# A change to a kernel

A Trainium2 kernel in Tile. Each change is traced through the code before it is run; then its result is given, and at the end why.

## The inputs

From the reference program:

~~~python
D_MODEL = 1024
BATCH = 1
SEQ = 512
DEPTH = 1
D_MIX = D_MODEL
D_NSA = D_MIX // 2
D_CONV = D_MIX - D_NSA
HEAD_DIM = 64
N_HEADS = D_NSA // HEAD_DIM
N_KV = 2
REP = N_HEADS // N_KV
KV_W = N_KV * HEAD_DIM
N_GATES = 3 * N_HEADS
D_IN = D_NSA + 6 * KV_W + N_GATES + 3 * D_CONV
L_CMP = 32
S_CMP = 16
L_SLC = 64
N_SEL = 16
WINDOW = 512
Q_BLOCK = 128
CMP_HIDDEN = 256
CONV_W = 3
D_FF = 2816
N_BUCKETS = 32
MAX_DIST = 128
RMS_EPS = 1e-6
NEG = -1e30
FORCE_BONUS = 1e4
kernel_name = "hybrid_nsa_shortconv_convffn_block"
_drawn_inputs = setup_inputs
def setup_inputs(seed: int = 0) -> dict:
    key = jax.random.key(seed)
    ks = jax.random.split(key, 20)
    def nrm(k, shape, scale):
        return jax.random.normal(k, shape, jnp.float32) * scale
    return {
        'x': nrm(ks[0], (BATCH, SEQ, D_MODEL), 1.0),
        'norm_mix_pre': 1.0 + nrm(ks[1], (DEPTH, D_MODEL), 0.05),
        'norm_mix_post': 1.0 + nrm(ks[2], (DEPTH, D_MODEL), 0.05),
        'norm_ffn_pre': 1.0 + nrm(ks[3], (DEPTH, D_MODEL), 0.05),
        'norm_ffn_post': 1.0 + nrm(ks[4], (DEPTH, D_MODEL), 0.05),
        'w_in': nrm(ks[5], (DEPTH, D_MODEL, D_IN), D_MODEL ** -0.5),
        'pe_cmp_k': nrm(ks[6], (DEPTH, L_CMP, HEAD_DIM), 0.5),
        'pe_cmp_v': nrm(ks[7], (DEPTH, L_CMP, HEAD_DIM), 0.5),
        'w_cmp_k1': nrm(ks[8], (DEPTH, L_CMP * HEAD_DIM, CMP_HIDDEN), (L_CMP * HEAD_DIM) ** -0.5),
        'w_cmp_k2': nrm(ks[9], (DEPTH, CMP_HIDDEN, HEAD_DIM), CMP_HIDDEN ** -0.5),
        'w_cmp_v1': nrm(ks[10], (DEPTH, L_CMP * HEAD_DIM, CMP_HIDDEN), (L_CMP * HEAD_DIM) ** -0.5),
        'w_cmp_v2': nrm(ks[11], (DEPTH, CMP_HIDDEN, HEAD_DIM), CMP_HIDDEN ** -0.5),
        'rel_bias': nrm(ks[12], (N_HEADS, N_BUCKETS), 0.5),
        'conv_mix_w': nrm(ks[13], (DEPTH, CONV_W, D_CONV), CONV_W ** -0.5),
        'w_out': nrm(ks[14], (DEPTH, D_MIX, D_MODEL), D_MIX ** -0.5),
        'w_ffn_up': nrm(ks[15], (DEPTH, D_MODEL, 2 * D_FF), D_MODEL ** -0.5),
        'ffn_conv_w': nrm(ks[16], (DEPTH, CONV_W, 2 * D_FF), CONV_W ** -0.5),
        'w_ffn_down': nrm(ks[17], (DEPTH, D_FF, D_MODEL), D_FF ** -0.5),
    }
def setup_inputs(seed=0):
    import zlib
    import numpy as np
    out = dict(_drawn_inputs(seed))
    spreads = {}
    factors = {'pe_cmp_k': 3.597}
    for name, (base, spread) in spreads.items():
        noise = np.random.default_rng([zlib.crc32(name.encode()), seed]).standard_normal(out[name].shape)
        drawn = base * np.exp(spread * noise) if base else spread * noise
        out[name] = jnp.asarray(drawn.astype(out[name].dtype))
    for name, factor in factors.items():
        out[name] = (out[name] * factor).astype(out[name].dtype)
    return out
~~~

## The kernel

This version passes the check below.

~~~python
import math
from contextlib import ExitStack
from itertools import chain
import numpy as np
import concourse.bass as bass
import concourse.tile as tile
from concourse import mybir
from concourse._compat import with_exitstack
from concourse.masks import make_identity
F32 = mybir.dt.float32
F32R = mybir.dt.float32r
AF = mybir.ActivationFunctionType
ALU = mybir.AluOpType
AX = mybir.AxisListType
S = 512
D = 1024
P = 128
NT = S // P
KT = D // P
HD = 64
NH = 8
NG = 2
NB = 32
NCMP = 31
DFF = 2816
NF = DFF // P
EPS = 1e-6
BIG = 1e30
TRV, OLD, PTAP = 3, 1, ()
CB = lambda m, s, p: s
CS = lambda n, i, g, bs: i > 0 and g == 1 and bs[0] == 0
FEXP, FIN = 1.0, 0.5
NWARM, NB1, PRB = 13, 3, 3
LOADS = "T0 w T1 T2 w T3 T4 T5 w T6 T7", "x0 x1 v x2 x3 s0", "s1"
POOL_LO = {f"c1_{c}" for c in range(0, 8, 2)} | {"v1"}
T_TILES = 20
def f32(ap):
    return ap.bitcast(F32)
class Stream:
    def __init__(self, nc, raw, ring, items, loads=3, splits=2):
        self.nc, self.raw, self.ring, self.items = nc, raw, ring, items
        self.loads, self.splits = loads, splits
        self.raws, self.tiles = [], []
        self.at = 0
        self.pool_lo = set()
        self.other = {}
    def _load(self):
        n = len(self.raws)
        src, cols, name = self.items[n][:3]
        t = self.raw.tile([P, 1024], F32, tag="raw", name=f"raw_{name}")
        self.nc.sync.dma_start(t[:, :cols], src)
        self.raws.append(t)
    def _split(self):
        n = len(self.tiles)
        _, cols, name = self.items[n][:3]
        pool, tag, bufs = self.other.get(name, (self.ring, "ring", None))
        t = pool.tile([P, 2, 1024], F32R, tag=tag, bufs=bufs, name=f"w_{name}")
        self.nc.scalar.activation(t[:, 0, :cols], self.raws[n][:, :cols], AF.Copy)
        eng = self.nc.gpsimd if name in self.pool_lo else self.nc.vector
        eng.tensor_tensor(t[:, 1, :cols], self.raws[n][:, :cols], f32(t[:, 0, :cols]),
                                     op=ALU.subtract)
        self.tiles.append(t)
    def ahead(self, splits, loads):
        last = len(self.items)
        while len(self.tiles) < min(self.at + splits, last):
            while len(self.raws) <= len(self.tiles):
                self._load()
            self._split()
        while len(self.raws) < min(self.at + loads, last):
            self._load()
    def next(self, ahead=None):
        ahead = self.splits if ahead is None else ahead
        self.ahead(1, 1)
        t = self.tiles[self.at]
        self.at += 1
        self.ahead(ahead, ahead + self.loads)
        return t
@with_exitstack
def block_kernel(ctx: ExitStack, tc: tile.TileContext, a, out):
    nc = tc.nc
    MM = nc.tensor.matmul
    act = nc.scalar.activation
    const = ctx.enter_context(tc.tile_pool(name="const", bufs=1))
    rawp = ctx.enter_context(tc.tile_pool(name="rawp", bufs=3))
    ringp = ctx.enter_context(tc.tile_pool(name="ringp", bufs=4))
    hpool = ctx.enter_context(tc.tile_pool(name="hpool", bufs=1))
    ps = ctx.enter_context(tc.tile_pool(name="ps", bufs=1, space=bass.MemoryType.PSUM))
    dram = ctx.enter_context(tc.tile_pool(name="dram", bufs=1, space=bass.MemoryType.DRAM))
    def bank(tag, bufs, name):
        return ps.tile([P, 512], F32, tag=tag, bufs=bufs, name=name)
    mm_bank = lambda name: bank("mm", 3, name)
    sc_bank = lambda name: bank("sc", 2, name)
    pt_bank = lambda name: bank("pt", 2, name)
    o_bank = lambda name: bank("o", 1, name)
    def split(hi, lo, src):
        act(hi, src, AF.Copy)
        nc.vector.tensor_tensor(lo, src, f32(hi), op=ALU.subtract)
    VK = [0, 2, 5, KT]
    items = [(a["w_v"][:, 280 * VK[n]:280 * VK[n + 1]], 280 * (VK[n + 1] - VK[n]), f"v{n}") for n in range(3)]
    wt = lambda n, name: (a["w_t"][n].rearrange("p k c -> p (k c)"), 1024, name)
    c1 = lambda c: (a["w_c1"][c].rearrange("p l c -> p (l c)"), 1024, f"c1_{c}")
    items += [wt(2, "k0"), wt(3, "k1"), wt(4, "q0"), wt(5, "q1"), wt(0, "c0"), wt(1, "c1")]
    items += [c1(0), c1(1), wt(6, "q2"), c1(2), c1(3), wt(7, "q3")] + [c1(c) for c in range(4, 8)]
    items += [wt(n, f"t{n}") for n in range(8, T_TILES)]
    OK = [4, 5, 6, 7, 0, 1, 2, 3]
    items += [(a["w_o"][k * P:(k + 1) * P, :], 1024, f"o{k}") for k in OK]
    UP = [m + h * NF for m in range(NF) for h in range(2)]
    items += [(a["w_u"][m].rearrange("p k c -> p (k c)"), 1024, f"u{m}") for m in UP]
    items += [(a["w_d"][f * P:(f + 1) * P, :], 1024, f"d{f}") for f in range(NF)]
    W = Stream(nc, rawp, ringp, items)
    W.pool_lo |= POOL_LO
    def mm3(dst, wh, wl, xh, xl, first, last):
        MM(dst, wh, xh, start=first, stop=False)
        MM(dst, wh, xl, start=False, stop=False)
        MM(dst, wl, xh, start=False, stop=last)
    opool_cm = tc.tile_pool(name="opool", bufs=2)
    opool = opool_cm.__enter__()
    ph1_cm = tc.tile_pool(name="ph1", bufs=1)
    ph1 = ph1_cm.__enter__()
    def r16(name, dt=F32):
        return ph1.tile([P, 4096], dt, tag="r16", bufs=3, name=name)
    def t2(name):
        return ph1.tile([P, 520], F32, tag="t2", bufs=3, name=name)
    startup = tc.manual_schedule()
    startup.__enter__()
    first = const.tile([P, 1], F32, name="first")
    nc.vector.memset(first, 0.0)
    act(first, first, AF.Exp)
    gT = const.tile([P, KT], F32, name="gT")
    nc.sync.dma_start(gT, a["g_mix_pre"])
    xT = r16("xT").rearrange("p (k s) -> p k s", k=KT)
    xt = r16("xt").rearrange("p (t d) -> p t d", t=NT)
    oh = t2("oh")
    relT = const.tile([NB, NH], F32, name="relT")
    nc.sync.dma_start(oh[:NB, :S], a["onehot"])
    nc.sync.dma_start(relT, a["relT"])
    zero = ph1.tile([P, S], F32R, tag="pth", bufs=2, name="zero")
    nc.vector.memset(f32(zero), 0.0)
    wu = mm_bank("wu")
    for n in range(NWARM):
        MM(wu, zero[:, :P], zero, start=n == 0, stop=n == NWARM - 1)
    vec = t2("vec")
    vbig = ph1.tile([NH, P], F32, tag="gz", bufs=1, name="vbig")
    nc.gpsimd.memset(vbig, BIG)
    vd = dram.tile([NH, 640], F32, name="vd")
    vrows = [dram.tile([P, 4 * 640], F32, name=f"vrows{n}") for n in range(2)]
    def load(what):
        if what == "w":
            W.ahead(0, len(W.raws) + 1)
        elif what == "v":
            nc.sync.dma_start(vd[:, :S], vec[:NH, :S])
            nc.sync.dma_start(vd[:, S:], vbig)
        elif what[0] == "s":
            n = int(what[1])
            nc.sync.dma_start(vrows[n], bass.AP(tensor=vd.tensor, offset=vd.offset + n * 4 * 640,
                                                ap=[[0, P], [1, 4 * 640]]))
        elif what[0] == "T":
            k = int(what[1])
            nc.sync.dma_start(xT[:, k, :], a["xT"][k * P:(k + 1) * P, :])
        else:
            t = int(what[1])
            nc.sync.dma_start(xt[:, t, :], a["x"][t * P:(t + 1) * P, :])
    for what in LOADS[0].split():
        load(what)
    mhalf = const.tile([P, 1], F32, name="mhalf")
    nc.gpsimd.memset(mhalf, -0.5)
    ident = const.tile([P, P], F32, name="ident")
    make_identity(nc, ident)
    zc = [ph1.tile([P, NH, 32], F32, name=f"zc{n}") for n in range(2)]
    bd = ph1.tile([P, 2, 4, P], F32R, name="bd")
    for z in zc:
        nc.gpsimd.memset(z, 0.0)
    nc.gpsimd.memset(f32(bd), 0.0)
    G = const.tile([P, NT, 24], F32, name="G")
    KC = const.tile([P, 2, NG, 32], F32R, name="KC")
    VC = const.tile([P, NG, 2, HD], F32R, name="VC")
    def rstd_of(sa, sb, name):
        r = const.tile([P, 1], F32, tag="rstd", bufs=4, name=name)
        if sb is None:
            nc.gpsimd.tensor_scalar(r, sa, 1.0, EPS, op0=ALU.mult, op1=ALU.add)
        else:
            nc.gpsimd.tensor_scalar(r, sa, sb, EPS, op0=ALU.add, op1=ALU.add)
        nc.gpsimd.tensor_tensor(r, r, mhalf, op=ALU.pow)
        return r
    def stat(name):
        return const.tile([P, 2], F32, tag="stat", bufs=8, name=name)
    hT = hpool.tile([P, 2, KT, S], F32R, name="hT", tag="hT")
    def transposes(t, q, src, name):
        tr = pt_bank(f"tr_{name}_{t}_{q}")
        for k in range(4):
            nc.tensor.transpose(tr[:, k * P:(k + 1) * P],
                                src[:, (4 * q + k) * P:(4 * q + k + 1) * P], ident)
        return tr.rearrange("p (k c) -> p k c", k=4)
    def split_turned(dst, t, q, tr):
        split(dst[:, 0, 4 * q:4 * q + 4, t * P:(t + 1) * P], dst[:, 1, 4 * q:4 * q + 4, t * P:(t + 1) * P], tr)
    def transposed(dst, t, src, name):
        for q in range(2):
            split_turned(dst, t, q, transposes(t, q, src, name))
    V2 = ph1.tile([P, NT, 2, NG, 2, HD], F32R, name="V2")
    R = const.tile([P, 2, NT], F32, name="R")
    Rb = ph1.tile([P, S], F32, name="Rb")
    ones = ph1.tile([P, P], F32, tag="ptl", bufs=2, name="ones")
    nc.gpsimd.memset(ones, 1.0)
    pvs = [o_bank("pv0"), sc_bank("pv1"), sc_bank("pv2"), pt_bank("pv3")]
    wv = []
    for k in range(KT):
        act(hT[:, 0, k, :], xT[:, k, :], AF.Copy, scale=gT[:, k:k + 1])
        nc.vector.scalar_tensor_tensor(hT[:, 1, k, :], xT[:, k, :], gT[:, k:k + 1], f32(hT[:, 0, k, :]),
                                       op0=ALU.mult, op1=ALU.subtract)
        if k == NB1:
            pb = mm_bank("pb")
            MM(pb[:NH, :], relT, oh[:NB, :S], start=True, stop=True)
            act(vec[:NH, :S], pb[:NH, :], AF.Copy, scale=-1.0)
            for what in LOADS[1].split():
                load(what)
        if k == 6:
            W.ahead(1, 1)
        if k in VK:
            wv.append(W.next(0))
        w, kk = wv[-1], k - VK[len(wv) - 1]
        mv = w[:, :, kk * 280:kk * 280 + 280]
        for t in range(NT):
            pv, tok = pvs[t][:, :280], slice(t * P, (t + 1) * P)
            MM(pv, hT[:, 0, k, tok], mv[:, 0], start=k == 0, stop=False)
            MM(pv, hT[:, 1, k, tok], mv[:, 0], start=False, stop=False)
            MM(pv, hT[:, 0, k, tok], mv[:, 1], start=False, stop=k == KT - 1)
    dgs = ph1.tile([P, S], F32, tag="pth", bufs=2, name="dgs")
    for what in LOADS[2].split():
        load(what)
    def square1(t):
        ss = stat(f"ss_{t}")
        act(xt[:, t, :], xt[:, t, :], AF.Square, scale=1.0 / 32.0, accum_out=ss[:, 0:1])
        nc.gpsimd.tensor_scalar(ss[:, 0:1], ss[:, 0:1], 1.0, EPS, op0=ALU.mult, op1=ALU.add)
        nc.gpsimd.tensor_tensor(R[:, 0, t:t + 1], ss[:, 0:1], mhalf, op=ALU.pow)
        nc.vector.tensor_scalar(dgs[:, t * P:(t + 1) * P], ident, R[:, 0, t:t + 1], None, op0=ALU.mult)
    def proj_steps(p, w, k0=0, k1=KT):
        for k in range(k0, k1):
            c = slice(k * P, (k + 1) * P)
            mm3(p, w[:, 0, c], w[:, 1, c], hT[:, 0, k, :], hT[:, 1, k, :], k == 0, k == KT - 1)
            yield
    def proj(name, ahead=None):
        p = mm_bank(f"pp_{name}")
        for _ in proj_steps(p, W.next(ahead)):
            pass
        return p
    W.ahead(2, 3)
    for t in range(NT):
        square1(t)
    W.ahead(3, 3)
    pk = [proj("k0", 0), proj("k1", 0)]
    pq = pt_bank("pp_q0")
    wq = W.next(0)
    W.ahead(1, 2)
    for _ in proj_steps(pq, wq, 0, PRB):
        pass
    prb = mm_bank("prb")
    MM(prb, ones, dgs, start=True, stop=True)
    act(Rb, prb, AF.Copy)
    for _ in proj_steps(pq, wq, PRB, KT):
        pass
    nc.vector.tensor_scalar(R[:, 1], R[:, 0], -1.0, None, op0=ALU.mult)
    U = r16("U").rearrange("p (h u) -> p h u", h=NH)
    for n, v in enumerate(vrows):
        nc.sync.dma_start(U[:, 4 * n:4 * n + 4, :], bass.AP(tensor=v.tensor, offset=v.offset + P - 1,
                                                            ap=[[4 * 640 - 1, P], [640, 4], [1, S]]))
    def v_out(t):
        pv = pvs[t]
        r = R[:, 0, t:t + 1]
        src = pv[:, :256].rearrange("p (b d) -> p b d", d=HD)
        v2 = V2[:, t].rearrange("p b g s d -> p (b g) s d")
        act(v2[:, :, 0, :], src, AF.Copy, scale=r)
        nc.vector.scalar_tensor_tensor(v2[:, :, 1, :], src, r, f32(v2[:, :, 0, :]), op0=ALU.mult, op1=ALU.subtract)
        e = const.tile([P, 24], F32, tag="ge", bufs=2, name=f"ge_{t}")
        act(e, pv[:, 256:280], AF.Exp, scale=R[:, 1, t:t + 1])
        nc.vector.tensor_scalar(e, e, 1.0, None, op0=ALU.add)
        nc.vector.reciprocal(G[:, t, :], e)
    startup.__exit__(None, None, None)
    convw = const.tile([P, 4, 3], F32, name="convw")
    ffnw = const.tile([P, 2 * NF, 3], F32, name="ffnw")
    peT = const.tile([P, 2, 16], F32, name="peT")
    nc.sync.dma_start(peT, a["pe"])
    nc.sync.dma_start(convw, a["conv_w"])
    nc.sync.dma_start(ffnw, a["ffn_w"])
    rmask = const.tile([P, 1], F32, name="rmask")
    nc.gpsimd.memset(rmask, 1.0)
    nc.gpsimd.memset(rmask[:NCMP], 0.0)
    def normed(p, name):
        t = t2(name)[:, :S]
        nc.vector.tensor_tensor(t, p, Rb, op=ALU.mult)
        return t
    KK = r16("KK", F32R).rearrange("p (g s j b c) -> p g s j b c", g=NG, s=2, j=NT, b=2)
    for b in range(2):
        t = normed(pk[b], f"kt{b}")
        for g in range(NG):
            own = slice(g * HD, (g + 1) * HD)
            oth = slice((1 - g) * HD, (2 - g) * HD)
            src = t[own, :].rearrange("p (j c) -> p j c", j=NT)
            split(KK[own, g, 0, :, b, :], KK[own, g, 1, :, b, :], src)
            nc.sync.dma_start(f32(KK[oth, g, :, :, b, :]), f32(KK[own, g, :, :, b, :]))
    for t in range(NT):
        v_out(t)
    Q2 = r16("Q2", F32R).rearrange("p (h t) -> p h t", h=NH)
    def queries(qa, p):
        p = normed(p, f"qt{qa}")
        for e in range(2):
            own = slice(e * HD, (e + 1) * HD)
            oth = slice((1 - e) * HD, (2 - e) * HD)
            h = 2 * qa + e
            act(Q2[own, h, :], p[own, :], AF.Copy, scale=-0.125)
            nc.vector.scalar_tensor_tensor(Q2[oth, h, :], p[own, :], -0.125, f32(Q2[own, h, :]),
                                           op0=ALU.mult, op1=ALU.subtract)
    queries(0, pq)
    queries(1, proj("q1"))
    X = opool.tile([P, 16, 2, 2, NG, 32], F32R, tag="o16", name="X")
    nc.vector.memset(f32(X[:, :, :, :, :, NCMP:]), 0.0)
    def blocks(kv, p):
        p = normed(p, f"ct{kv}")
        for lh in range(2):
            x32 = ph1.tile([P, 8, NG, 32], F32, tag="t2", bufs=3, name=f"x32_{kv}_{lh}")
            for lp in range(2):
                for g in range(NG):
                    src = p[g * HD:(g + 1) * HD, :]
                    v = bass.AP(tensor=src.tensor, offset=src.offset + lp + 16 * lh,
                                ap=[src.ap[0], [2, 8], [16, NCMP]])
                    pev = peT[lp * HD:(lp + 1) * HD, kv, lh * 8:lh * 8 + 8]
                    nc.vector.tensor_tensor(
                        x32[lp * HD:(lp + 1) * HD, :, g, :NCMP], v,
                        pev[:, :, None].to_broadcast([HD, 8, NCMP]), op=ALU.add)
            ls = slice(lh * 8, lh * 8 + 8)
            split(X[:, ls, kv, 0, :, :NCMP], X[:, ls, kv, 1, :, :NCMP], x32[:, :, :, :NCMP])
    phs = {}
    def hidden_steps(c):
        if c == 0:
            phs[0] = mm_bank("ph")
        w = W.next()
        for l in range(2):
            l2 = 2 * c + l
            for kv in range(2):
                xs = X[:, l2, kv].rearrange("p s g n -> p (s g n)")
                for s in range(2):
                    cc = slice(l * 512 + kv * 256, l * 512 + kv * 256 + 256)
                    MM(phs[0][:, kv * 256:kv * 256 + 256], xs, w[:, s, cc],
                       start=l2 == 0 and kv == 0 and s == 0, stop=l2 == 15 and kv == 1 and s == 1)
            yield
    def second_layer():
        w2 = ph1.tile([P, 2, 2, HD], F32, tag="gz", bufs=1, name="w2")
        nc.sync.dma_start(w2, a["w_c2"])
        ph = phs[0]
        g1 = t2("g1")
        act(g1[:HD, :S], ph[HD:, :], AF.Copy)
        nc.vector.tensor_tensor(g1[:HD, :S], ph[:HD, :], g1[:HD, :S], op=ALU.add)
        act(g1[:HD, :S], g1[:HD, :S], AF.Gelu_apprx_tanh)
        pg = pt_bank("pg")
        for n in range(4):
            nc.tensor.transpose(pg[:, n * HD:(n + 1) * HD], g1[:HD, n * P:(n + 1) * P], ident[:HD, :HD])
        GT = ph1.tile([P, 2, HD], F32, tag="t2", bufs=3, name="GT")
        GV = ph1.tile([P, 2, NG, 4, 32], F32, tag="t2", bufs=3, name="GV")
        pgv = pg[:, :256].rearrange("p (v f c) -> p v f c", v=2, f=2)
        nc.vector.tensor_copy(GT, pgv[:, 0])
        for g in range(NG):
            nc.vector.tensor_copy(GV[:, :, g], pgv[:, 1, :, None, 32 * g:32 * g + 32].to_broadcast([P, 2, 4, 32]))
        pc = pt_bank("pc")
        for hf in range(2):
            MM(pc[:HD, :HD], w2[:, hf, 0, :], GT[:, hf, :], start=hf == 0, stop=hf == 1)
        split(KC[:HD, 0], KC[:HD, 1], pc[:HD, :HD].rearrange("p (g n) -> p g n", g=NG))
        nc.sync.dma_start(f32(KC[HD:]), f32(KC[:HD]))
        for g in range(NG):
            pvc = pt_bank(f"pvc{g}")
            for hf in range(2):
                MM(pvc[:, :HD], GV[:, hf, g].rearrange("p r n -> p (r n)"), w2[:, hf, 1, :],
                   start=hf == 0, stop=hf == 1)
            split(VC[:, g, 0, :], VC[:, g, 1, :], pvc[:, :HD])
    def pre_steps():
        for kv in range(2):
            p = mm_bank(f"pp_c{kv}")
            yield from proj_steps(p, W.next())
            blocks(kv, p)
        yield from hidden_steps(0)
        yield from hidden_steps(1)
        for qa in (2, 3):
            p = mm_bank(f"pp_q{qa}")
            yield from proj_steps(p, W.next())
            queries(qa, p)
            if qa == 2:
                yield from hidden_steps(2)
                yield from hidden_steps(3)
        for c in range(4, 8):
            yield from hidden_steps(c)
        second_layer()
        yield
    oTc = opool.tile([P, 2, 4, S], F32R, tag="o16", name="oTc")
    oTn = opool.tile([P, 2, 4, S], F32R, tag="o16", name="oTn")
    def conv_steps():
        for c in range(4):
            pcg = mm_bank(f"pcg{c}")
            yield from proj_steps(pcg, W.next())
            z = t2(f"cz{c}")
            nc.vector.tensor_tensor(z[:, 2:S + 2], pcg, Rb, op=ALU.mult)
            nc.gpsimd.memset(z[:, :2], 0.0)
            pxt = mm_bank(f"pxt{c}")
            yield from proj_steps(pxt, W.next())
            nc.vector.tensor_tensor(z[:, 2:S + 2], pxt, z[:, 2:S + 2], op=ALU.mult)
            nc.gpsimd.tensor_tensor(z[:, 2:S + 2], z[:, 2:S + 2], Rb, op=ALU.mult)
            t = t2(f"ct{c}")
            nc.gpsimd.tensor_scalar(t[:, :S], z[:, 2:S + 2], convw[:, c, 2:3], 1.0, op0=ALU.mult, op1=ALU.mult)
            for tap in (1, 0):
                (nc.gpsimd if tap in PTAP else nc.vector).scalar_tensor_tensor(t[:, :S], z[:, tap:S + tap], convw[:, c, tap:tap + 1], t[:, :S],
                                               op0=ALU.mult, op1=ALU.add)
            nc.gpsimd.tensor_tensor(t[:, :S], t[:, :S], Rb, op=ALU.mult)
            pbg = mm_bank(f"pbg{c}")
            yield from proj_steps(pbg, W.next())
            nc.vector.tensor_tensor(t[:, :S], pbg, t[:, :S], op=ALU.mult)
            split(oTc[:, 0, c, :], oTc[:, 1, c, :], t[:, :S])
    filler = chain(pre_steps(), conv_steps())
    def fill(n):
        for _ in range(n):
            next(filler, None)
    zs = {}
    pcs = {}
    def compressed_scores(i, h0, h1):
        if i not in pcs:
            pcs[i] = CB(mm_bank, sc_bank, pt_bank)(f"pcs{i}")
        pcv = pcs[i].rearrange("p (h s n) -> p h s n", h=NH, s=2)
        for h in range(h0, h1):
            MM(pcv[:, h], Q2[:, h, i * P:(i + 1) * P], KC[:, :, h // 4, :],
               start=True, stop=True)
    def compressed_softmax(i):
        nv = 8 * i + 7
        z = zs[i] = zc[i % 2]
        if i < 2:
            nc.gpsimd.memset(z[:, :, nv:], 0.0)
        pcv = pcs[i].rearrange("p (h s n) -> p h s n", h=NH, s=2)
        zv = z[:, :, :nv]
        u0 = 384 - P * i + 31
        uv = U[:, :, u0:u0 + 16 * (nv - 1) + 1:16]
        nc.vector.tensor_tensor(zv, pcv[:, :, 0, :nv], uv, op=ALU.add)
        nc.vector.tensor_tensor(zv, pcv[:, :, 1, :nv], zv, op=ALU.add)
        m = const.tile([P, NH], F32, tag="cm", bufs=2, name=f"cm{i}")
        nc.vector.tensor_reduce(m, zv, axis=AX.X, op=ALU.min)
        nc.vector.tensor_tensor(zv, zv, m[:, :, None].to_broadcast([P, NH, nv]), op=ALU.subtract)
        act(zv, zv, AF.Exp, scale=-1.0)
        sm = const.tile([P, NH], F32, tag="csm", bufs=2, name=f"csm{i}")
        nc.vector.tensor_reduce(sm, zv, axis=AX.X, op=ALU.add)
        nc.vector.reciprocal(sm, sm)
        gv = G[:, i, :].rearrange("p (h b) -> p h b", b=3)[:, :, 0]
        nc.vector.tensor_tensor(sm, sm, gv, op=ALU.mult)
        if i == 0:
            nc.vector.tensor_scalar(sm, sm, rmask, None, op0=ALU.mult)
        nc.vector.tensor_tensor(zv, zv, sm[:, :, None].to_broadcast([P, NH, nv]), op=ALU.mult)
    class Part:
        def __init__(self, i, g, bs):
            self.i, self.g, self.bs, self.n = i, g, bs, f"{i}{g}{bs[0]}"
            self.p, self.nk = {}, P * (i + 1)
            nb = len(bs)
            self.sums = const.tile([P, 4, nb], F32, tag=f"sums{nb}", bufs=2, name=f"sums{self.n}")
            self.mins = const.tile([P, 4, nb], F32, tag=f"mins{nb}", bufs=2, name=f"mins{self.n}")
        def score(self, r):
            i, g, nk = self.i, self.g, self.nk
            h = 4 * g + r
            q = Q2[:, h, i * P:(i + 1) * P]
            sc = sc_bank(f"sc{self.n}{r}")
            p = self.p[r] = ph1.tile([P, S], F32, tag="P", bufs=8, name=f"P{self.n}{r}")
            n = nk * len(self.bs)
            for s in range(2):
                k = KK[:, g, s, :i + 1, self.bs[0], :] if i else KK[:, g, s, 0].rearrange("p b c -> p (b c)")
                MM(sc[:, :n], q, k, start=s == 0, stop=s == 1)
            for b in range(len(self.bs)):
                v = p[:, b * nk:(b + 1) * nk]
                m = self.mins[:, r, b:b + 1]
                nc.vector.tensor_tensor_reduce(v, sc[:, b * nk:(b + 1) * nk], U[:, h, 384 - P * i:S], 1.0, 3e38,
                                               ALU.add, ALU.min, m)
                act(v, v, AF.Exp, bias=m, scale=-1.0, accum_out=self.sums[:, r, b:b + 1])
        def scale(self, r0=0, r1=4):
            i, g, nk, bs = self.i, self.g, self.nk, self.bs
            sums = self.sums[:, r0:r1]
            nc.vector.reciprocal(sums, sums)
            gv = G[:, i, 12 * g:12 * g + 12].rearrange("p (r b) -> p r b", b=3)
            nc.vector.tensor_tensor(sums, sums, gv[:, r0:r1, 1 + bs[0]:2 + bs[-1]], op=ALU.mult)
            for r in range(r0, r1):
                for b in range(len(bs)):
                    v = self.p[r][:, b * nk:(b + 1) * nk]
                    nc.gpsimd.tensor_scalar(v, v, self.sums[:, r, b:b + 1], 1.0, op0=ALU.mult, op1=ALU.mult)
        def chunks(self):
            return [(b, j) for b in range(len(self.bs)) for j in range(self.i + 1)]
        def turn(self, b, j):
            tr = pt_bank(f"tr{self.n}{b}{j}")
            c0 = b * self.nk + j * P
            for r in range(4):
                nc.tensor.transpose(tr[:, r * P:(r + 1) * P], self.p[r][:, c0:c0 + P], ident)
            pth = ph1.tile([P, S], F32R, tag="pth", bufs=2, name=f"pth{self.n}{b}{j}")
            ptl = ph1.tile([P, S], F32R, tag="ptl", bufs=2, name=f"ptl{self.n}{b}{j}")
            split(pth, ptl, tr)
            return pth, ptl
        def pv(self, o, b, j, pt, first, last):
            v = V2[:, j, self.bs[b], self.g].rearrange("p s d -> p (s d)")
            MM(o, v, pt[0], start=first, stop=False)
            MM(o, v, pt[1], start=False, stop=last)
    def compressed_turn(i, g):
        tr = pt_bank(f"trc{i}{g}")
        nc.tensor.transpose(tr[:, :P], zs[i][:, 4 * g:4 * g + 4, :].rearrange("p r n -> p (r n)"), ident)
        zt = ph1.tile([P, 2, P], F32R, tag="gz", bufs=1, name=f"zt{i}{g}")
        split(zt[:, 0, :], zt[:, 1, :], tr[:, :P])
        for r in range(4):
            rows = slice(32 * r, 32 * r + 32)
            nc.sync.dma_start(f32(bd[rows, :, r, :]), f32(zt[rows]))
    def compressed_pv(o, g):
        vc = VC[:, g].rearrange("p s d -> p (s d)")
        for s in range(2):
            MM(o, vc, bd[:, s].rearrange("p r c -> p (r c)"), start=False, stop=s == 1)
    def finish(o, i, g):
        tok = slice(i * P, (i + 1) * P)
        t = t2(f"olo{i}{g}")
        act(t[:HD, :S], o[HD:, :], AF.Copy)
        ov = o[:HD, :].rearrange("p (k e c) -> p k e c", e=2, c=P)
        tv = t[:HD, :S].rearrange("p (k e c) -> p k e c", e=2, c=P)
        f = ph1.tile([P, 2, P], F32, tag="gz", bufs=1, name=f"fin{i}{g}")
        for e in range(2):
            nc.vector.tensor_tensor(f[e * HD:(e + 1) * HD], ov[:, :, e, :], tv[:, :, e, :], op=ALU.add)
        split(oTn[:, 0, 2 * g:2 * g + 2, tok], oTn[:, 1, 2 * g:2 * g + 2, tok], f)
    parts = []
    for i in range(NT - 1, -1, -1):
        for g in range(NG):
            parts += [(i, g, (0, 1))] if i == 0 else [(i, g, (0,)), (i, g, (1,))]
    nsteps = len(parts)
    PRE1, PRE2 = 8 * 4 + 2 * 4, 8 + 1
    cur = Part(*parts[0])
    for r in range(4):
        cur.score(r)
        if r % 2:
            cur.scale(r - 1, r + 1)
    o = None
    done = 0
    for n, (i, g, bs) in enumerate(parts):
        nxt = Part(*parts[n + 1]) if n + 1 < nsteps else None
        first, last = bs[0] == 0, bs[-1] == 1
        if n < 2:
            want = (PRE1, PRE1 + PRE2)[n]
        else:
            want = PRE1 + PRE2 + int(96 * ((n - 1) / (nsteps - 2)) ** FEXP)
        inner = int((want - done) * FIN) if n != 1 else 0
        fill(want - done - inner)
        done = want
        if n == 1:
            compressed_scores(i, 0, NH)
            compressed_softmax(i)
        if first:
            o = o_bank(f"o{i}{g}")
        if OLD and last and g == 1 and i:
            compressed_scores(i - 1, 0, NH)
            compressed_softmax(i - 1)
        todo = cur.chunks()
        pend = None
        for m in range(max(4, len(todo))):
            if nxt and m < 4:
                nxt.score(m)
                if not OLD and CS(n, i, g, bs):
                    compressed_scores(i - 1, 2 * m, 2 * m + 2)
                    if m == 3:
                        compressed_softmax(i - 1)
                if m % 2:
                    nxt.scale(m - 1, m + 1)
            if m < len(todo):
                pt = cur.turn(*todo[m])
                if m == 0 and (first if n > 1 else last):
                    compressed_turn(i, g)
            else:
                pt = None
            fill(inner * (m + 1) // 4 - inner * m // 4 if m < 4 else 0)
            if pend:
                cur.pv(o, *pend[0], pend[1], first and pend[0] == todo[0], False)
            pend = (todo[m], pt) if pt else None
        if pend:
            cur.pv(o, *pend[0], pend[1], first and pend[0] == todo[0], False)
        if last:
            compressed_pv(o, g)
            finish(o, i, g)
        cur = nxt
    fill(1000)
    ph1_cm.__exit__(None, None, None)
    late = ctx.enter_context(tc.tile_pool(name="late", bufs=1, reuse_waits="tile", side="right"))
    x1 = late.tile([P, NT, D], F32, name="x1")
    h2T = hpool.tile([P, 2, KT, S], F32R, tag="hT", name="h2T")
    LAST_O, LAST = 4, 3
    def token_major(w_tiles, ys, acts, on_half, on_tile, order):
        for t in range(NT):
            for hf in range(2):
                for w, k in zip(w_tiles, order):
                    one(ys[t, hf], acts, w, k, t, hf, False, k == order[-1])
                on_half(t, hf)
            on_tile(t)
    def one(y, acts, w, k, t, hf, first, last):
        oh_, ol_ = acts(k, t)
        cs = slice(hf * 512, (hf + 1) * 512)
        MM(y, oh_, w[:, 0, cs], start=first, stop=False)
        MM(y, ol_, w[:, 0, cs], start=False, stop=False)
        MM(y, oh_, w[:, 1, cs], start=False, stop=last)
    with tc.tile_pool(name="ph2", bufs=1, reuse_waits="tile") as ph2:
        g1t = ph2.tile([P, D], F32, name="g1t")
        g2t = ph2.tile([P, D], F32, name="g2t")
        nc.sync.dma_start(g1t, a["g_mix_post"].broadcast_to([P, D]))
        nc.sync.dma_start(g2t, a["g_ffn_pre"].broadcast_to([P, D]))
        nc.sync.dma_start(x1, a["x"].rearrange("(t p) d -> p t d", p=P))
        for k in OK[-LAST_O:]:
            W.other[f"o{k}"] = (ph2, "wl", LAST_O)
        def oacts(k, t):
            o_ = oTn if k < 4 else oTc
            tok = slice(t * P, (t + 1) * P)
            return o_[:, 0, k % 4, tok], o_[:, 1, k % 4, tok]
        banks = {(0, 0): pt_bank, (0, 1): pt_bank, (1, 0): mm_bank, (1, 1): mm_bank,
                 (2, 0): mm_bank, (2, 1): o_bank, (3, 0): sc_bank, (3, 1): sc_bank}
        sweep = [(1, 0), (1, 1), (2, 0), (3, 0), (3, 1), (0, 0), (0, 1), (2, 1)]
        ys = {th: banks[th](f"y{th[0]}{th[1]}") for th in sweep}
        for n, k in enumerate(OK[:-LAST_O]):
            w = W.next()
            for th in sweep:
                one(ys[th], oacts, w, k, *th, n == 0, False)
        ssq, tts = {}, {}
        def half_done(t, hf):
            if hf == 0:
                ssq[t] = stat(f"ssy{t}")
                tts[t] = ph2.tile([P, D], F32, tag="tt", bufs=3, name=f"tt{t}")
            cs = slice(hf * 512, (hf + 1) * 512)
            junk = ph2.tile([P, S], F32, tag="junk", bufs=2, name=f"jk{t}{hf}")
            act(junk, ys[t, hf], AF.Square, scale=1.0 / 32.0, accum_out=ssq[t][:, hf:hf + 1])
            nc.vector.tensor_tensor(tts[t][:, cs], ys[t, hf], g1t[:, cs], op=ALU.mult)
            if TRV == 0 and hf == 0 and t >= 2:
                transposed(h2T, t - 2, tts[t - 2], "h2")
            if TRV == 1 and hf == 1 and t in (1, 2):
                transposed(h2T, t - 1, tts[t - 1], "h2")
            if TRV == 2 and hf == 0 and t in (2, 3):
                transposed(h2T, t - 2, tts[t - 2], "h2")
        def tile_done(t):
            r = rstd_of(ssq[t][:, 0:1], ssq[t][:, 1:2], f"rsy{t}")
            s2 = stat(f"ss2_{t}")
            for hf in range(2):
                cs = slice(hf * 512, (hf + 1) * 512)
                nc.vector.scalar_tensor_tensor(x1[:, t, cs], tts[t][:, cs], r, x1[:, t, cs],
                                               op0=ALU.mult, op1=ALU.add)
                act(tts[t][:, cs], x1[:, t, cs], AF.Square, scale=1.0 / 32.0, accum_out=s2[:, hf:hf + 1])
            if TRV == 3 and t in (1, 2):
                transposed(h2T, t - 1, tts[t - 1], "h2")
            r = rstd_of(s2[:, 0:1], s2[:, 1:2], f"rs2_{t}")
            nc.vector.scalar_tensor_tensor(tts[t], x1[:, t, :], r, g2t, op0=ALU.mult, op1=ALU.mult)
        W.ahead(LAST_O + 2, LAST_O + 3)
        wl = [W.next(2) for _ in range(LAST_O)]
        token_major(wl, ys, oacts, half_done, tile_done, OK[-LAST_O:])
        def up_mm(pu, w, cols):
            for k in range(KT):
                c = slice(k * P, (k + 1) * P)
                mm3(pu[:, cols], w[:, 0, c], w[:, 1, c], h2T[:, 0, k, cols], h2T[:, 1, k, cols],
                    k == 0, k == KT - 1)
        early = []
        W.ahead(3, 6)
        for n in range(3):
            w = W.next(3 - n)
            pu = mm_bank(f"pu{n}")
            up_mm(pu, w, slice(0, 256))
            early.append((w, pu))
            if n:
                transposed(h2T, n + 1, tts[n + 1], "h2")
        for w, pu in early:
            up_mm(pu, w, slice(256, 512))
    opool_cm.__exit__(None, None, None)
    ph3 = ctx.enter_context(tc.tile_pool(name="ph3", bufs=1, reuse_waits="tile"))
    aT = ph3.tile([P, NF, 2, S], F32R, name="aT")
    def cv(name):
        return ph3.tile([P, S], F32, tag="cv", bufs=6, name=name)
    def up_conv(m, pu):
        t = cv(f"cv{m}")
        act(t, pu, AF.Copy, scale=ffnw[:, m, 2:3])
        nc.vector.scalar_tensor_tensor(t[:, 1:], pu[:, :S - 1], ffnw[:, m, 1:2], t[:, 1:], op0=ALU.mult, op1=ALU.add)
        nc.vector.scalar_tensor_tensor(t[:, 2:], pu[:, :S - 2], ffnw[:, m, 0:1], t[:, 2:], op0=ALU.mult, op1=ALU.add)
        return t
    ts = {}
    for n, m in enumerate(UP):
        if n < len(early):
            pu = early[n][1]
        else:
            w = W.next()
            pu = mm_bank(f"pu{n}")
            up_mm(pu, w, slice(0, S))
        ts[m] = up_conv(m, pu)
        if m >= NF:
            f = m - NF
            tg, tu = ts[f], ts[m]
            act(tg, tg, AF.Gelu_apprx_tanh)
            nc.vector.tensor_tensor(tg, tg, tu, op=ALU.mult)
            split(aT[:, f, 0, :], aT[:, f, 1, :], tg)
    def dacts(f, t):
        tok = slice(t * P, (t + 1) * P)
        return aT[:, f, 0, tok], aT[:, f, 1, tok]
    banks = {(0, 0): pt_bank, (0, 1): pt_bank, (1, 0): o_bank, (1, 1): sc_bank,
             (2, 0): sc_bank, (2, 1): mm_bank, (3, 0): mm_bank, (3, 1): mm_bank}
    ys = {th: banks[th](f"z{th[0]}{th[1]}") for th in banks}
    for f in range(NF - LAST):
        w = W.next()
        for th in banks:
            one(ys[th], dacts, w, f, *th, f == 0, False)
    gpo = ph3.tile([P, D], F32, name="gpo")
    nc.sync.dma_start(gpo, a["g_ffn_post"].broadcast_to([P, D]))
    fin = {}
    def half_done(t, hf):
        if hf == 0:
            fin[t] = stat(f"ssz{t}")
        junk, tt = cv(f"jz{t}{hf}"), cv(f"tz{t}{hf}")
        act(junk, ys[t, hf], AF.Square, scale=1.0 / 32.0, accum_out=fin[t][:, hf:hf + 1])
        nc.vector.tensor_tensor(tt, ys[t, hf], gpo[:, hf * 512:(hf + 1) * 512], op=ALU.mult)
        fin[t, hf] = tt
    def tile_done(t):
        r = rstd_of(fin[t][:, 0:1], fin[t][:, 1:2], f"rsz{t}")
        for hf in range(2):
            cs = slice(hf * 512, (hf + 1) * 512)
            nc.vector.scalar_tensor_tensor(fin[t, hf], fin[t, hf], r, x1[:, t, cs], op0=ALU.mult, op1=ALU.add)
            nc.sync.dma_start(out[t * P:(t + 1) * P, cs], fin[t, hf])
    wl = [W.next(1) for _ in range(LAST)]
    token_major(wl, ys, dacts, half_done, tile_done, list(range(NF - LAST, NF)))
def _bucket_onehot():
    d = np.arange(S)
    df = np.maximum(d, 1).astype(np.float32)
    large = 16 + (np.log(df / np.float32(16)) / np.float32(math.log(8.0)) * np.float32(16)).astype(np.int32)
    bucket = np.where(d < 16, d, np.minimum(large, NB - 1))
    m = np.zeros((NB, S), np.float32)
    m[bucket, S - 1 - d] = 1.0
    return m
def _layout(i):
    w = i["w_in"][0]
    def cols(c0, n=P):
        return w[:, c0:c0 + n].reshape(KT, P, n).transpose(1, 0, 2)
    order = [512, 640, 768, 1024] + [P * q for q in range(4)]
    for c in range(4):
        order += [1816 + P * c, 2328 + P * c, 1304 + P * c]
    w_v = np.concatenate([cols(896), cols(1152, 152)], axis=2).reshape(P, KT * 280)
    c1 = np.stack([i["w_cmp_k1"][0].reshape(16, P, 256), i["w_cmp_v1"][0].reshape(16, P, 256)], axis=2)
    c2 = np.stack([i["w_cmp_k2"][0].reshape(2, P, HD), i["w_cmp_v2"][0].reshape(2, P, HD)], axis=2)
    pe = np.stack([i["pe_cmp_k"][0].reshape(16, P).T, i["pe_cmp_v"][0].reshape(16, P).T], axis=1)
    arrays = {
        "x": i["x"][0],
        "xT": i["x"][0].T,
        "g_mix_pre": i["norm_mix_pre"][0].reshape(KT, P).T, "g_mix_post": i["norm_mix_post"],
        "g_ffn_pre": i["norm_ffn_pre"], "g_ffn_post": i["norm_ffn_post"],
        "w_t": np.stack([cols(c) for c in order]),
        "w_v": w_v,
        "w_c1": c1.reshape(8, 2, P, 512).transpose(0, 2, 1, 3),
        "w_c2": c2.transpose(1, 0, 2, 3),
        "pe": pe,
        "relT": i["rel_bias"].T,
        "onehot": _bucket_onehot(),
        "conv_w": i["conv_mix_w"][0].reshape(3, 4, P).transpose(2, 1, 0),
        "ffn_w": i["ffn_conv_w"][0].reshape(3, 2 * NF, P).transpose(2, 1, 0),
        "w_o": i["w_out"][0],
        "w_u": i["w_ffn_up"][0].reshape(KT, P, 2 * NF, P).transpose(2, 1, 0, 3),
        "w_d": i["w_ffn_down"][0],
    }
    return {k: np.ascontiguousarray(v) for k, v in arrays.items()}
def kernel(**inputs):
    import concourse.bacc as bacc
    from concourse.bass_utils import run_bass_kernel_spmd
    arrays = _layout({k: np.asarray(v) for k, v in inputs.items()})
    nc = bacc.Bacc("TRN2", target_bir_lowering=False, num_devices=1)
    a = {k: nc.dram_tensor(f"in_{k}", v.shape, mybir.dt.from_np(v.dtype), kind="ExternalInput").ap()
         for k, v in arrays.items()}
    out = nc.dram_tensor("out_0", (S, D), F32, kind="ExternalOutput").ap()
    with tile.TileContext(nc) as tc:
        block_kernel(tc, a, out)
    r = run_bass_kernel_spmd(nc, [{f"in_{k}": v for k, v in arrays.items()}], core_ids=[0])
    return r.results[0]["out_0"].reshape(1, S, D)
~~~

## The check

Each version is built for the chip and then run in the instruction-level simulator with its race detector on. The run must end, and the outputs must be finite and agree with the reference within bounds. A version can fail by a data race, a semaphore race, a deadlock, NaN or inf, wrong values, a read of memory that it has not written, or a refusal by the build. The simulator fills memory that was never written with NaN and refuses most reads of bytes that still belong to an earlier tile. Tile gives a tile its slot at its first write; tiles of one tag take their slots in the order in which the code first writes them, while other ready work may be reordered; a deadlock over slots is found when the kernel is built.

## Change 1, to the kernel above

~~~diff
--- before.py
+++ after.py
@@ -30,7 +30,7 @@
 CB = lambda m, s, p: s
 CS = lambda n, i, g, bs: i > 0 and g == 1 and bs[0] == 0
 FEXP, FIN = 1.0, 0.5
-NWARM, NB1, PRB = 13, 3, 3
+NWARM, NB1, NB2, PRB = 13, 1, 3, 3
 LOADS = "T0 w T1 T2 w T3 T4 T5 w T6 T7", "x0 x1 v x2 x3 s0", "s1"
 POOL_LO = {f"c1_{c}" for c in range(0, 8, 2)} | {"v1"}
 T_TILES = 20
@@ -99,8 +99,8 @@
     items = [(a["w_v"][:, 280 * VK[n]:280 * VK[n + 1]], 280 * (VK[n + 1] - VK[n]), f"v{n}") for n in range(3)]
     wt = lambda n, name: (a["w_t"][n].rearrange("p k c -> p (k c)"), 1024, name)
     c1 = lambda c: (a["w_c1"][c].rearrange("p l c -> p (l c)"), 1024, f"c1_{c}")
-    items += [wt(2, "k0"), wt(3, "k1"), wt(4, "q0"), wt(5, "q1"), wt(0, "c0"), wt(1, "c1")]
-    items += [c1(0), c1(1), wt(6, "q2"), c1(2), c1(3), wt(7, "q3")] + [c1(c) for c in range(4, 8)]
+    items += [wt(2, "k0"), wt(3, "k1"), wt(0, "c0"), wt(4, "q0"), wt(5, "q1"), wt(1, "c1")]
+    items += [wt(6, "q2"), c1(0), c1(1), c1(2), c1(3), wt(7, "q3")] + [c1(c) for c in range(4, 8)]
     items += [wt(n, f"t{n}") for n in range(8, T_TILES)]
     OK = [4, 5, 6, 7, 0, 1, 2, 3]
     items += [(a["w_o"][k * P:(k + 1) * P, :], 1024, f"o{k}") for k in OK]
@@ -210,6 +210,7 @@
         if k == NB1:
             pb = mm_bank("pb")
             MM(pb[:NH, :], relT, oh[:NB, :S], start=True, stop=True)
+        if k == NB2:
             act(vec[:NH, :S], pb[:NH, :], AF.Copy, scale=-1.0)
             for what in LOADS[1].split():
                 load(what)
@@ -248,15 +249,15 @@
         square1(t)
     W.ahead(3, 3)
     pk = [proj("k0", 0), proj("k1", 0)]
-    pq = pt_bank("pp_q0")
+    pc0 = pt_bank("pp_c0")
     wq = W.next(0)
     W.ahead(1, 2)
-    for _ in proj_steps(pq, wq, 0, PRB):
+    for _ in proj_steps(pc0, wq, 0, PRB):
         pass
     prb = mm_bank("prb")
     MM(prb, ones, dgs, start=True, stop=True)
     act(Rb, prb, AF.Copy)
-    for _ in proj_steps(pq, wq, PRB, KT):
+    for _ in proj_steps(pc0, wq, PRB, KT):
         pass
     nc.vector.tensor_scalar(R[:, 1], R[:, 0], -1.0, None, op0=ALU.mult)
     U = r16("U").rearrange("p (h u) -> p h u", h=NH)
@@ -309,8 +310,6 @@
             act(Q2[own, h, :], p[own, :], AF.Copy, scale=-0.125)
             nc.vector.scalar_tensor_tensor(Q2[oth, h, :], p[own, :], -0.125, f32(Q2[own, h, :]),
                                            op0=ALU.mult, op1=ALU.subtract)
-    queries(0, pq)
-    queries(1, proj("q1"))
     X = opool.tile([P, 16, 2, 2, NG, 32], F32R, tag="o16", name="X")
     nc.vector.memset(f32(X[:, :, :, :, :, NCMP:]), 0.0)
     def blocks(kv, p):
@@ -328,6 +327,9 @@
                         pev[:, :, None].to_broadcast([HD, 8, NCMP]), op=ALU.add)
             ls = slice(lh * 8, lh * 8 + 8)
             split(X[:, ls, kv, 0, :, :NCMP], X[:, ls, kv, 1, :, :NCMP], x32[:, :, :, :NCMP])
+    blocks(0, pc0)
+    for qa in range(2):
+        queries(qa, proj(f"q{qa}"))
     phs = {}
     def hidden_steps(c):
         if c == 0:
@@ -371,19 +373,16 @@
                    start=hf == 0, stop=hf == 1)
             split(VC[:, g, 0, :], VC[:, g, 1, :], pvc[:, :HD])
     def pre_steps():
-        for kv in range(2):
-            p = mm_bank(f"pp_c{kv}")
-            yield from proj_steps(p, W.next())
-            blocks(kv, p)
-        yield from hidden_steps(0)
-        yield from hidden_steps(1)
+        p = mm_bank("pp_c1")
+        yield from proj_steps(p, W.next())
+        blocks(1, p)
         for qa in (2, 3):
             p = mm_bank(f"pp_q{qa}")
             yield from proj_steps(p, W.next())
             queries(qa, p)
             if qa == 2:
-                yield from hidden_steps(2)
-                yield from hidden_steps(3)
+                for c in range(4):
+                    yield from hidden_steps(c)
         for c in range(4, 8):
             yield from hidden_steps(c)
         second_layer()
@@ -522,7 +521,7 @@
         for g in range(NG):
             parts += [(i, g, (0, 1))] if i == 0 else [(i, g, (0,)), (i, g, (1,))]
     nsteps = len(parts)
-    PRE1, PRE2 = 8 * 4 + 2 * 4, 8 + 1
+    PRE1, PRE2 = 8 * 3 + 4, 4 + 1
     cur = Part(*parts[0])
     for r in range(4):
         cur.score(r)
~~~

### Trace

1. The hunks, in order.
   - Constants: `NB1` becomes 1 and `NB2 = 3` is new.
   - `items`: the order after k1 becomes c0, q0, q1, c1, q2, c1_0..c1_3, q3, c1_4..c1_7.
   - Startup loop: the `pb` matmul (tag mm) moves to k == 1. The copy to `vec` and `LOADS[1]` stay at k == 3.
   - Startup projection: the `pt` bank holds `pc0` instead of `pq`.
   - `queries(0, pq)` and `queries(1, proj("q1"))` go. After `blocks` come `blocks(0, pc0)` and a loop over q0, q1 (mm banks, tag t2, Q2, X).
   - `pre_steps`: c1 projection, q2, hidden 0 to 3, q3, hidden 4 to 7, `second_layer`.
   - `PRE1, PRE2 = 8 * 3 + 4, 4 + 1`.

2. Constants and the split of `pb`. `MM(pb[:NH, :], relT, oh[:NB, :S], ...)` now runs in trip k = 1, and `act(vec[:NH, :S], pb...)` in trip 3. Does anything take the mm slot between? The mm tag has 3 slots: wu, pb, then pp_k0. The loop's other matmuls write `pvs`, in tags o, sc and pt. `relT` and `oh` are loaded before `LOADS[0]`. `NB2` has one use, and k reaches 3 once. The bank stays pb's until the copy, and `vec` is still written before the `"v"` load reads it. Closed by `if k == NB2:` preceding `load(what)`.

3. Does the stream hand each consumer its own weights? `next` returns `self.tiles[self.at]`, so position decides. Items 0 to 2 go to the v loop, 3 and 4 to `proj("k0")` and `proj("k1")`, and 5 (c0) to `wq`. Items 6 and 7 (q0, q1) go to the new loop. In `pre_steps`, item 8 (c1) goes to pp_c1 and item 9 (q2) to the qa = 2 pass. Items 10 to 13 go to hidden 0 to 3, item 14 (q3) to qa = 3, and items 15 to 18 to hidden 4 to 7. The `wt` indices 0, 4, 5, 1, 6, 7 keep their names' columns in `order`. The order agrees at every trip.

4. Is the new `pc0` bank sound? pt has two slots, pv3 and pp_c0. `proj_steps(pc0, wq, 0, PRB)` covers k 0 to 2 and the second call k 3 to 7, so start falls at k = 0 and stop at k = 7. `prb` is in tag mm, another bank, and its third successor in that tag waits for pb's copy, already issued. The name `pc` in `second_layer` is local and distinct from `pc0`. Nothing clears the group's bits midway.

5. Is everything that `blocks(0, pc0)` reads written by then? It reads `peT`, loaded after startup, and `Rb`, written by `act(Rb, prb, AF.Copy)`. X's column NCMP is zeroed just above. Tag t2 (3 slots) now sees oh, vec, kt0, kt1, ct0, x32_0_0, x32_0_1, qt0, qt1. ct0 is live across both x32 tiles: three slots at once. With ct0 and x32_0_0 live, kt1 must be released for x32_0_1, and its readers are the KK splits issued before. qt0 then needs one of the three slots released, and ct0's readers are the adds just issued. No cycle. Tag r16 keeps its first-write order xT, xt, U, KK, Q2. Closed by the earlier KK loop preceding every Q2 write.

6. Now the step counts. `proj_steps` yields once per k: 8. In `hidden_steps` the `yield` stands at the indent of `l2 = 2 * c + l`, inside `for l in range(2):`, so each c gives 2 steps. The old total checks this: 16 for c0 and c1, 16 for q2 and q3, 8 × 2 = 16 for hidden, 1 after `second_layer()`, which is 49 = 40 + 9, the old PRE1 + PRE2. So two per c is right.

7. The new generator: c1 is steps 1 to 8, q2 is 9 to 16, and hidden 0 to 3 is 17 to 24. q3 is 25 to 32, hidden 4 to 7 is 33 to 40, and `second_layer()` runs on step 41. The new constants give PRE1 = 28 and PRE1 + PRE2 = 33. Does the loop reach 41 before `second_layer`'s results are needed?

8. Trip n = 0: want = 28, inner = int(28 × 0.5) = 14, so `fill(14)` runs first. Then the inner fills at m = 0 to 3 add 3, 4, 3, 4 = 14. Steps 1 to 28 are done: q3 has half its k. In this trip `nxt` is (3, 0, (1,)), whose scores use heads 0 to 3, written by queries 0 and 1. Those are sound.

9. Trip n = 1: want = 33, inner = 0 and `fill(5)` runs steps 29 to 33. Step 33 first resumes after q3's last yield, so `queries(3, p)` is issued, then hidden 4 with l = 0. Q2 heads 6 and 7 therefore exist. Hidden 4's second half, hidden 5 to 7 and `second_layer` do not.

10. Straight after that comes `compressed_scores(i, 0, NH)` with i = 3: `MM(pcv[:, h], Q2[:, h, ...], KC[:, :, h // 4, :], ...)`. Who writes KC? Only `split(KC[:HD, 0], KC[:HD, 1], pc...)` and `nc.sync.dma_start(f32(KC[HD:]), f32(KC[:HD]))`, both inside `second_layer`. KC is declared by `const.tile` with no memset. Can another line advance `filler` in between? `fill` is called only in this loop and as `fill(1000)` at the end, and the first call in this trip stops at 33. Eight steps are missing, so the eight matmuls read KC with no earlier write traced.

11. Could scheduling reorder the read after the later write? Dependencies follow the traced order: the later write in `second_layer` becomes a write after this read, held behind it. So the read takes bytes that nothing has filled, on every schedule. `compressed_pv(o, g)` at the end of n = 1 reads VC equally early: VC's only writer is `split(VC[:, g, 0, :], ...)` in `second_layer`, and with inner = 0 no fill intervenes.

12. Later trips: n = 2 has want = 33 + int(96 × 0) = 33, so `second_layer` is still absent; at n = 3 want is 33 + 8 = 41 and it runs at last. Tag o16 has X in one slot and oTn, first written by `finish` at n = 1, in the other. oTc then waits for X's last hidden matmul, which comes at step 40, before the conv steps. No slot cycle appears there.

13. Weighing: the stream order, the banks, tag t2 and the pb split all hold. The certain fault is the count of 33 against 41, which lets the compressed scores at n = 1 read KC before any write. The simulator fills such bytes with NaN, but the read of a never-written tile itself comes first, ahead of NaN reaching an output. A refusal at the build over a tile with no slot is the lesser possibility. The forecast is a failure by a read of memory never written.

Verdict before the run: it reads memory that it has not written, or goes out of bounds (chance of passing: 3 in 100).

### Result

The version read memory that it had not written, or went out of bounds.

~~~text
RuntimeError: Attempt to read data for sbuf tensor KC_141 (id: 24) accessed memory that's uninitialized
~~~

## Trying a fix

Step 10 found this fault: `KC_141` in the message is the `KC` that `compressed_scores(3, 0, NH)` reads at step 33, before `second_layer()` at step 41. `fill` must be granted 32 steps at n = 0 and 9 at n = 1, which also covers VC.

~~~diff
--- before.py
+++ after.py
@@ -522,5 +522,5 @@
             parts += [(i, g, (0, 1))] if i == 0 else [(i, g, (0,)), (i, g, (1,))]
     nsteps = len(parts)
-    PRE1, PRE2 = 8 * 3 + 4, 4 + 1
+    PRE1, PRE2 = 8 * 3 + 2 * 4, 8 + 1
     cur = Part(*parts[0])
     for r in range(4):
~~~

PRE1 = 32 ends trip n = 0 after q3's last matmuls, and `fill(9)` at n = 1 runs `queries(3, p)`, hidden 4 to 7 and `second_layer()` before the compressed scores. With 96 conv steps the total stays exact at 137. The remaining risk is a slot cycle or race that the early stop hid: the new c0 order in tag t2, or the mm banks of q0 and q1. Both look sound in the code. Chance of passing: 90 in 100.

The patched version passed the check.

The pass confirms that 32 and 9 steps suffice for KC and VC, and that nothing the early stop hid, in tag t2 or the mm banks, fails the check; the patched version was not run on a chip. The split into 32 and 9 is not required, as the text before the run says: KC and VC need only that 41 steps have been traced before the compressed scores at n = 1. It cures the fault by running the producer before its reader, and keeps the whole reordering. It gives up only the smaller step counts, which left the producer out. The code shows no other count to mend.

## Why change 1 failed

The counts passed to `fill` alone decide which steps of `filler` are traced before a read. The rule is that Tile takes dependencies from the traced order: a read traced ahead of its producer has the later write ordered behind it. The old kernel was protected by 40 + 9 = 49, its own generator's total.

A chip would be harmed too: the compressed scores of the last query block would use whatever bytes SBUF held.

The trace in hindsight. The cause is right, and the patched version's pass bears it out. Steps 6, 7, 9 and 10 decided it.

Step 12 is false at "n = 2 has want = 33 + int(96 × 0) = 33" and "at n = 3 want is 33 + 8 = 41". With `nsteps` 14, n = 2 gives 33 + int(96 × 1/12) = 41 and n = 3 gives 49, so `second_layer` runs within n = 2.

Step 4 is false at "its third successor in that tag waits for pb's copy": the order is wu, pb, pp_k0, pp_k1, prb, so `prb` itself takes pb's slot.

Step 11's early VC read at n = 1 stands in the failing code; no run reached it, and the patched version runs VC's writer first. The pass settles the doubts of steps 2 to 5 for the simulator.

To carry over. When work moves out of a generator advanced by counted steps, recount its yields up to the step that writes each tile, and compare that with the count run before the tile's first read.
